# A change to a kernel

A Trainium2 kernel in raw Bass. Each change is traced through the code before it is run; then its result is given, and at the end why.

## The inputs

From the reference program:

~~~python
D_MODEL = 1024
BATCH = 1
SEQ = 512
DEPTH = 1
CHUNK = 64
N_META = 16
Q_BLOCK = 128
EPS = 1e-6
GLA_HEADS = 4
GLA_DK = 64
GLA_DV = 128
GLA_GATE_RANK = 16
GLA_TAU = 16.0
GLA_QK = GLA_HEADS * GLA_DK
GLA_VW = GLA_HEADS * GLA_DV
MLA_HEADS = 4
MLA_Q_RANK = 256
MLA_KV_RANK = 128
MLA_NOPE = 128
MLA_ROPE = 64
MLA_V = 128
MLA_OUT = MLA_HEADS * MLA_V
ROPE_BASE = 10000.0
D_MIX = GLA_VW + MLA_OUT
IN_WIDTHS = (GLA_QK, GLA_QK, GLA_VW, GLA_VW, GLA_GATE_RANK, MLA_Q_RANK, MLA_KV_RANK, MLA_ROPE)
D_IN = sum(IN_WIDTHS)
N_GROUPS = 8
EXPERTS_PER_GROUP = 8
N_EXPERTS = N_GROUPS * EXPERTS_PER_GROUP
TOP_K = 2
D_EXPERT = 512
MOE_BLOCK = 128
HG_HEADS = 8
HG_DK = 64
HG_DV = 64
HG_WIDTH = HG_HEADS * HG_DK
CONV_WIDTH = 512
CONV_K = 3
N_BRANCH = 2
PEER_HEADS = 8
PEER_NKEYS = 128
PEER_N = PEER_NKEYS * PEER_NKEYS
PEER_QDIM = 256
PEER_HALF = PEER_QDIM // 2
PEER_TOPK = 16
PEER_BLOCK = 128
IN_SPLITS = [HG_WIDTH] * 4 + [CONV_WIDTH] * 3 + [N_BRANCH * D_MODEL]
def setup_inputs(seed=0):
    out = dict(first_inputs(seed))
    for name, value in second_inputs(seed + 1).items():
        if name != "x":
            out[name + "_2"] = value
    return out
def setup_inputs(seed=0):
    import zlib
    import numpy as np
    out = dict(_drawn_inputs(seed))
    spreads = {}
    factors = {'mla_q_norm': 4.65,
     'mla_kv_norm': 3.791,
     'router_group_b': 11.61,
     'router_expert_b': 12.656,
     'hg_lb_logits_2': 4.142,
     'hg_out_norm_g_2': 12.171,
     'norm_final_g_2': 23.859,
     'gla_b_a': 3.236,
     'gla_out_norm': 6.238,
     'ffn_norm': 3.574,
     'norm_ffn_g_2': 10.805}
    for name, (base, spread) in spreads.items():
        noise = np.random.default_rng([zlib.crc32(name.encode()), seed]).standard_normal(out[name].shape)
        drawn = base * np.exp(spread * noise) if base else spread * noise
        out[name] = __import__('jax').numpy.asarray(drawn.astype(out[name].dtype))
    for name, factor in factors.items():
        out[name] = (out[name] * factor).astype(out[name].dtype)
    return out
~~~

## The kernel

This version passes the check below. Parts that the changes do not touch are left out, as marked.

~~~python
from contextlib import ExitStack
import numpy as np
import concourse.bass as bass
from concourse import mybir
F32 = mybir.dt.float32
U32 = mybir.dt.uint32
I32 = mybir.dt.int32
ACT = mybir.ActivationFunctionType
ALU = mybir.AluOpType
AX = mybir.AxisListType
P = 128
D = 1024
KD = D // P
SEQ = 512
META = 16
L = META + SEQ
NT = SEQ // P
EPS = 1e-6
CHUNK = 64
MAIN = slice(META, L)
PIECES = (slice(0, META), MAIN)
GLA_H, GLA_DK, GLA_DV, GLA_TAU, GATE_RANK = 4, 64, 128, 16.0, 16
MLA_H, NOPE, ROPE, MLA_V = 4, 128, 64, 128
N_GROUPS, PER_GROUP, D_EXPERT = 8, 8, 512
N_EXPERTS = N_GROUPS * PER_GROUP
KE = D_EXPERT // P
SLOTS = 64
SPILL = (2 * SEQ - 1) // SLOTS
MOE_BLOCKS = N_EXPERTS + SPILL + 1
HG_H, HG_D = 8, 64
# ... lines 31 to 38 stand in the diff
    at = 0
    for name, width in names:
        VEC[name] = slice(at, at + width)
        at += width
    return at
VEC_W = _vec([("mix", KD), ("ffn", KD), ("final", KD), ("mix2", KD), ("ffn2", KD), ("final2", KD),
              ("qn", 2), ("kvn", 1), ("gla_out", GLA_H), ("b_a", 2), ("hg_out", KH),
              ("lb0", KH), ("lb1", KH), ("conv", 3 * KH)])
class Chain:
    def __init__(self, engine, sem):
        self.engine, self.sem, self.n = engine, sem, 0
    def __call__(self, instruction):
        self.n += 1
        instruction.then_inc(self.sem, 1)
        self.engine.wait_ge(self.sem, self.n)
class Core:
    def __init__(self, nc, stack):
        self.nc, self.stack = nc, stack
        self.psum = stack.enter_context(nc.psum_tensor("psum", [P, 8, 512], F32))
        self.sems = []
    def sem(self, name):
        self.sems.append(self.nc.alloc_semaphore(name=name))
        return self.sems[-1]
# ... lines 62 to 65 left out
    def sb(self, name, shape, dt=F32):
        return self.stack.enter_context(self.nc.sbuf_tensor("sb_" + name, shape, dt))
    def stage(self, name):
        return Stage(self, name)
class Stage:
    def __init__(self, core, name):
        self.core, self.name = core, name
# ... lines 73 to 77 left out
    def sb(self, name, shape, dt=F32):
        return self.stack.enter_context(self.core.nc.sbuf_tensor(f"{self.name}_{name}", shape, dt))
    def sem(self, name):
        return self.core.sem(f"{self.name}_{name}")
def norm(core, name, src, dst, gain, dim, pieces=(slice(0, SEQ),)):
    nc, ps = core.nc, core.psum
    nk = src.shape[1]
    width = src.shape[2]
    with core.stage(name) as st:
        sq = st.sb("sq", [P, nk, width])
        mean = st.sb("mean", [P, width])
        inv = st.sb("inv", [P, width])
        rs = st.sb("rs", [P, width])
        sq_ready, ss_ready = st.sem("sq"), st.sem("ss")
        inv_ready, rs_ready, own = st.sem("inv"), st.sem("rs"), st.sem("own")
        with nc.Block() as block:
            @block.scalar
            def _(act):
                for k in range(nk):
                    act.activation(sq[:, k], src[:, k], ACT.Square).then_inc(sq_ready, 1)
                act.wait_ge(inv_ready, 1)
                act.activation(rs[:], inv[:], ACT.Sqrt).then_inc(rs_ready, 1)
            @block.tensor
            def _(pe):
                for k in range(nk):
                    pe.wait_ge(sq_ready, k + 1)
                    for b, c in enumerate(pieces):
                        last = nc.tensor.matmul(ps[:, b, 0:c.stop - c.start], core.ones[:], sq[:, k, c],
                                                start=k == 0, stop=k == nk - 1)
                last.then_inc(ss_ready, 1)
            @block.vector
            def _(dve):
# ... lines 110 to 114 left out
                dve.reciprocal(inv[:], mean[:]).then_inc(inv_ready, 1)
# ... lines 116 to 119 left out
def project(core, name, w, rhs, n_tiles, pieces, finish, on_vector=False):
    nc, ps = core.nc, core.psum
    nk = rhs.shape[1]
    U = 4
    turns = n_tiles // U
    assert n_tiles % U == 0
    with core.stage(name) as st:
        wb = st.sb("w", [P, U, nk, P])
        w_ready = [st.sem(f"w{u}") for u in range(U)]
        summed = [st.sem(f"sum{u}") for u in range(U)]
        out_free = [st.sem(f"free{u}") for u in range(U)]
        with nc.Block() as block:
            @block.sync
            def _(sp):
                with sp.Fori(0, turns) as t:
                    for u in range(U):
                        sp.wait_ge(summed[u], t)
                        sp.dma_start(wb[:, u], w[t * U + u]).then_inc(w_ready[u], 16)
            @block.tensor
            def _(pe):
                with pe.Fori(0, turns) as t:
                    for u in range(U):
# ... lines 142 to 147 left out
                        last.then_inc(summed[u], 1)
            def empty(engine):
                with engine.Fori(0, turns) as t:
                    for u in range(U):
                        engine.wait_ge(summed[u], t + 1)
# ... lines 153 to 157 left out
                def _(dve):
                    empty(dve)
            else:
                @block.scalar
                def _(act):
                    empty(act)
def setup(core, A):
    nc = core.nc
    core.h = core.sb("h", [P, KD, L])
    core.ones = core.sb("ones", [P, P])
    core.ident = core.sb("ident", [P, P])
    core.vec = core.sb("vec", [P, VEC_W])
    loaded = core.sem("setup_loaded")
    with nc.Block() as block:
        @block.sync
        def _(sp):
            sp.dma_start(core.h[:], A["xT"]).then_inc(loaded, 16)
            sp.dma_start(core.vec[:], A["vectors"]).then_inc(loaded, 16)
            sp.dma_start(core.ident[:], A["ident"]).then_inc(loaded, 16)
            sp.wait_ge(loaded, 48)
        @block.gpsimd
        def _(pool):
            pool.memset(core.ones[:], 1.0)
def by_token(core, name, w, xn, out, tiles, extra=None):
    nc, ps = core.nc, core.psum
    nk, width = w.shape[1], w.shape[2]
    with core.stage(name) as st:
        wb = st.sb("w", [P, nk, width])
        w_ready, summed, copied = st.sem("w"), st.sem("sum"), st.sem("copied")
# ... lines 187 to 191 left out
            def _(sp):
                sp.dma_start(wb[:], w).then_inc(w_ready, 16)
                if extra:
                    sp.dma_start(xw[:], extra[0]).then_inc(w_ready, 16)
# ... lines 196 to 210 left out
            def _(act):
                for j, (i, c0, n) in enumerate(tiles):
                    act.wait_ge(summed, j + 1)
                    act.activation(out[0:n, i], ps[0:n, i, 0:width], ACT.Copy)
                if extra:
                    act.wait_ge(summed, len(tiles) + 1)
                    for b, c in enumerate(extra[2]):
                        act.activation(extra[1][:, c], ps[0:m, 6 + b, 0:c.stop - c.start], ACT.Copy)
def gla(core, A, zT, v, a_low, y):
    nc, ps, vec, ident = core.nc, core.psum, core.vec, core.ident
    PAIRS, NC = 2, SEQ // CHUNK
    with core.stage("gla") as st:
# ... lines 223 to 231 left out
        loaded, gate_ps, lsig, decay = st.sem("loaded"), st.sem("gate"), st.sem("lsig"), st.sem("decay")
        acts, dves, logit_ready = st.sem("acts"), st.sem("dves"), st.sem("logit")
        b_ready, e_ready, k_ready = st.sem("b"), st.sem("e"), st.sem("k")
        kt_ps, kt_ready, u_ps, state_ready = st.sem("ktps"), st.sem("kt"), st.sem("u"), st.sem("state")
        s_ps, s_ready, o_ps = st.sem("sps"), st.sem("s"), st.sem("o")
        sq_ready, ss_ps, rs_ready, inv_ready, silu_ready = (
            st.sem(n) for n in ("sq", "ss", "rs", "inv", "silu"))
# ... lines 239 to 241 left out
        with nc.Block() as block:
            @block.sync
            def _(sp):
                sp.dma_start(wa2[:], A["w_a2"]).then_inc(loaded, 16)
                sp.dma_start(reset[:], A["reset"]).then_inc(loaded, 16)
                sp.dma_start(mask[:], A["chunk_causal"]).then_inc(loaded, 16)
# ... lines 248 to 323 left out
            def _(dve):
# ... lines 325 to 356 left out
                for p in range(PAIRS):
                    dve.wait_ge(u_ps, p + 1)
                    step(dve.tensor_copy(state[:, p, 0], update_at(0)))
                    for j in range(1, NC):
                        end = META + j * CHUNK - 1
# ... lines 362 to 386 left out
    nc, ps, vec, ident = core.nc, core.psum, core.vec, core.ident
# ... lines 388 to 400 left out
        loaded, q_ps, q_out, k_ps, k_out, v_ps, v_out = (st.sem(n) for n in ("ld", "qp", "qo", "kp", "ko", "vp", "vo"))
        r_ps, dves = st.sem("rp"), st.sem("dv")
        with nc.Block() as block:
            @block.sync
            def _(sp):
                for dst, src in ((wq, "w_qb"), (wkv, "w_kvb"), (cs, "rope_cos"), (sn, "rope_sin"), (rot, "rope_rot")):
                    sp.dma_start(dst[:], A[src]).then_inc(loaded, 16)
# ... lines 408 to 437 left out
            def _(act):
                for m in range(6):
                    act.wait_ge(q_ps, m + 1)
                    act.activation(q[:, m], ps[:, m % 2], ACT.Copy).then_inc(q_out, 1)
                for i in range(NT + 1):
                    n = P if i < NT else META
                    act.wait_ge(v_ps, i + 1)
                    act.activation(v[0:n, i], ps[0:n, 4 + i % 2], ACT.Copy).then_inc(v_out, 1)
# ... lines 446 to 464 left out
        stat = st.sb("stat", [P, 4, 16])
        s_ps, s_free, mx, ex, pn, t_ps, t_out, o_ps, o_out, dves2 = (
            st.sem(n) for n in ("s", "sf", "mx", "ex", "pn", "tp", "to", "op", "oo", "d2"))
# ... lines 468 to 565 left out
def route(core, A, t, T_rows, slot_tok, slots_u, gates, block_tok, spill):
    nc, ps, ident = core.nc, core.psum, core.ident
    NB = MOE_BLOCKS
    NS = SPILL + 1
# ... lines 570 to 572 left out
        tri, io, tok = st.sb("tri", [P, P]), st.sb("iota", [P, N_EXPERTS]), st.sb("tok", [P, NT], U32)
# ... lines 574 to 577 left out
        e8, ei = st.sb("e8", [P, NT, 8]), st.sb("ei", [P, NT, 8], U32)
        gd, gone = st.sb("gd", [P, NT, 8]), st.sb("gone", [P, NT, 8])
        gsum, gp = st.sb("gsum", [P, NT]), st.sb("gp", [P, NT])
        prod, el = st.sb("prod", [P, NT, PER_GROUP, N_GROUPS]), st.sb("el", [P, NT, PER_GROUP])
        gf, ef = st.sb("gf", [P, NT]), st.sb("ef", [P, NT, 2])
        ea, eo, er = st.sb("ea", [P, NT]), st.sb("eo", [P, NT]), st.sb("er", [P, NT])
        xf = st.sb("xf", [P, 2, NT])
        pick = st.sb("pick", [P, 2, NT, N_EXPERTS])
# ... lines 586 to 589 left out
        le, ex = st.sb("le", [P, NS, N_EXPERTS]), st.sb("ex", [P, NS + 1])
        loaded, log_ps, row_ps, row_free, row_out, saved = (st.sem(n) for n in ("ld", "lg", "rp", "rf", "ro", "sv"))
        own, a_in, a_out, pick_ready, rank_ps, slot_ready, zeroed = (
            st.sem(n) for n in ("own", "ai", "ao", "pk", "rk", "sr", "zd"))
# ... lines 594 to 722 left out
def experts(core, A, T_rows, Y_rows, block_tok, spill):
    nc, ps, ident = core.nc, core.psum, core.ident
    H, F = 2, D_EXPERT
    w_gate, w_up, w_down = A["w_gate"], A["w_up"], A["w_down"]
    with core.stage("moe") as st:
        wg, wu = st.sb("wg", [P, H, KD, F]), st.sb("wu", [P, H, KD, F])
        wd = st.sb("wd", [P, H, KE, D])
        idx = [st.sb(f"idx{u}", [SLOTS, 1], U32) for u in range(H)]
# ... lines 731 to 748 left out
            pool.tensor_copy(idx[u][:], block_tok[:, column]).then_inc(S["idx"][u], 1)
# ... lines 750 to 811 left out
        TURNS = N_EXPERTS // H
        with nc.Block() as block:
            @block.sync
            def _(sp):
                with sp.Fori(0, TURNS) as t:
                    for u in range(H):
                        sp.wait_ge(S["gu"][u], t)
                        expert_weights(sp, t * H + u, u)
                        sp.wait_ge(S["dn"][u], t)
                        down_weights(sp, t * H + u, u)
# ... lines 822 to 884 left out
        with nc.Block() as block:
            @block.sync
            def _(sp):
                def body(b):
                    e = sp.value_load(spill[0:1, slice_of(b)], min_val=0, max_val=N_EXPERTS - 1)
                    sp.wait_ge(S["gu"][0], TURNS + b)
                    expert_weights(sp, e, 0)
                    sp.wait_ge(S["dn"][0], TURNS + b)
                    down_weights(sp, e, 0)
                spilled(sp, body)
            @block.gpsimd
            def _(pool):
                spilled(pool, lambda b: gather(pool, slice_of(b + N_EXPERTS), 0, b + TURNS))
            @block.tensor
            def _(pe):
                def body(b):
                    turn_tokens(pe, 0, TURNS + b, TURNS)
                    gate_up(pe, 0, TURNS + b)
                    turn_hidden(pe, 0, TURNS + b, TURNS)
                    down(pe, 0, TURNS + b, TURNS)
                spilled(pe, body)
            @block.vector
            def _(dve):
                def body(b):
                    tokens_out(dve, 0, TURNS + b)
                    hidden(dve, 0, TURNS + b)
                    hidden_out(dve, 0, TURNS + b)
                spilled(dve, body)
            @block.scalar
            def _(act):
                def body(b):
                    gate_act(act, 0, TURNS + b)
                    result_out(act, b + N_EXPERTS, 0, TURNS + b)
                n_spill = spilled(act, body)
                act.wait_ge(S["ys"][0], (n_spill + TURNS) * 16)
                act.sem_inc(gate_act_end, 1)
def slice_of(n):
    return bass.ds(n, 1)
def combine(core, Y_flat, slots_u, gates):
    nc, ps, ident = core.nc, core.psum, core.ident
    with core.stage("comb") as st:
        g = st.sb("g", [P, 2, NT, D])
        own = st.sem("own")
        got = [st.sem(f"got{n}") for n in range(2 * NT)]
        mixed, t_ps, t_out = st.sem("mixed"), st.sem("tps"), st.sem("tout")
        with nc.Block() as block:
            @block.gpsimd
            def _(pool):
                for i in range(NT):
                    for j in range(2):
                        pool.indirect_dma_start(
                            out=g[:, j, i], out_offset=None, in_=Y_flat,
                            in_offset=bass.IndirectOffsetOnAxis(ap=slots_u[:, j, i:i + 1], axis=0)
                        ).then_inc(got[2 * i + j], 16)
# ... lines 939 to 951 left out
            def _(pe):
                pe.wait_ge(mixed, NT)
                for k in range(KD):
                    for i in range(NT):
                        last = nc.tensor.transpose(ps[:, k, i * P:(i + 1) * P], g[:, 0, i, k * P:(k + 1) * P], ident[:])
                    last.then_inc(t_ps, 1)
# ... lines 958 to 971 left out
def hgrn(core, A, z, v, y):
    nc, ps, vec, ident = core.nc, core.psum, core.vec, core.ident
    NC = SEQ // CHUNK
    NL = len(LEVELS) + 1
    with core.stage("hg") as st:
# ... lines 977 to 982 left out
        F = st.sb("F", [P, 2, KH, SEQ])
        Q, K = st.sb("Q", [P, 2, KH, SEQ]), st.sb("K", [P, 2, KH, SEQ])
# ... lines 985 to 994 left out
        with nc.Block() as block:
            @block.sync
            def _(sp):
                for dst, src in ((reset, "reset_main"), (mask[:], "level_masks"), (heads[:], "head_pairs")):
                    sp.dma_start(dst, A[src]).then_inc(loaded, 16)
# ... lines 1000 to 1037 left out
            def _(dve):
# ... lines 1039 to 1075 left out
                def queries(n):
                    dve.wait_ge(f_ready, n + 1)
                    if n >= 2:
                        dve.wait_ge(s_ps, NT * (n - 1))
                    step(dve.tensor_tensor(Q[:, n % 2], q, F[:, n % 2], ALU.mult))
                    dve.sem_inc(ql, 1)
# ... lines 1082 to 1086 left out
                dve.sem_inc(k_ready, 1)
# ... lines 1088 to 1103 left out
                dve.sem_inc(state_ready, 1)
                for n in range(NL):
# ... lines 1106 to 1110 left out
                    for i in range(NT):
                        s = n * NT + i
                        dve.wait_ge(s_ps, s + 1)
                        for half in range(2):
                            dve.copy_predicated(att[:, i, half],
                                                mask[:, n:n + 1].to_broadcast([P, KH, P]),
                                                ps[:, 2 * (s % 4) + half].rearrange("p (h c) -> p h c", c=P)
                                                ).then_inc(s_out, 1)
                for p in range(KH):
                    dve.wait_ge(ss_ps, p + 1)
                    step(dve.tensor_scalar(F[:, 0, p], ps[:, 4 + p], 1.0 / HG_D, EPS, ALU.mult, ALU.add))
                    dve.reciprocal(F[:, 1, p], F[:, 0, p]).then_inc(inv_ready, 1)
# ... lines 1123 to 1129 left out
            def _(pe):
                pe.wait_ge(loaded, 48)
# ... lines 1132 to 1144 left out
                for n in range(NL):
# ... lines 1146 to 1148 left out
                    for i in range(NT):
                        s = n * NT + i
                        if s >= 4:
                            pe.wait_ge(s_out, 2 * (s - 3))
# ... lines 1153 to 1159 left out
                        last.then_inc(s_ps, 1)
                pe.wait_ge(s_out, 2 * NL * NT)
# ... lines 1162 to 1174 left out
def convolve(core, z, y):
    nc, w = core.nc, core.vec[:, VEC["conv"]]
    with core.stage("conv") as st:
        own = st.sem("own")
        with nc.Block() as block:
            @block.scalar
            def _(act):
                act.activation(z[:, 3 * KH:], z[:, 3 * KH:], ACT.Sigmoid)
# ... lines 1183 to 1195 left out
def second_mixer(core, A):
    with core.stage("mix2") as st:
# ... lines 1198 to 1208 left out
        with core.stage("mix2b") as s2:
            z = s2.sb("z", [P, 28, SEQ])
            yb = s2.sb("yb", [P, KH, SEQ])
            project(core, "in2b", A["w_in2b"], xn, 28, seq,
                    lambda act, m, acc, c: act.activation(z[:, m], acc, ACT.Copy))
            convolve(core, z, yb)
            ga, gb = z[:, 12:20], z[:, 20:28]
            project(core, "bra", A["w_bra"], ya, KD, seq,
                    lambda dve, m, acc, c: dve.tensor_tensor(ga[:, m], ga[:, m], acc, ALU.mult), on_vector=True)
            project(core, "brb", A["w_brb"], yb, KD, seq,
                    lambda dve, m, acc, c: dve.tensor_tensor(gb[:, m], gb[:, m], acc, ALU.mult), on_vector=True)
            with core.nc.Block() as block:
                @block.vector
# ... lines 1222 to 1260 stand in the diff
                    for n in range(HS):
# ... lines 1262 to 1520 stand in the diff
        setup(core, A)
        first_mixer(core, A)
        first_ffn(core, A)
        core.recycle()
        second_mixer(core, A)
# ... lines 1526 to 1534 left out
def constants():
# ... lines 1536 to 1547 left out
    rot = np.zeros((P, P), np.float32)
# ... lines 1549 to 1551 left out
            rot[b + half + d, b + d] = -1.0
            rot[b + d, b + half + d] = 1.0
    c["rope_rot"] = rot
    c["reset_main"] = np.broadcast_to(starts[MAIN], (P, SEQ))
    masks = [(s // (2 * m) == t // (2 * m)) & (s % (2 * m) < m) & (t % (2 * m) >= m) for m in LEVELS] + [s == t]
# ... lines 1557 to 1563 stand in the diff
    return c
def lay_out(i):
    a = dict(constants())
    h = np.concatenate([i["meta_tokens"], i["x"][0]], axis=0)
    a["xT"] = h.T.reshape(KD, P, L).transpose(1, 0, 2)
    w = i["w_in"][0]
    kr = w[:, 1936:2000]
    a["w_in"] = _tiles(np.concatenate([w[:, 0:512], w[:, 1024:1536], w[:, 1552:1936], kr, kr], axis=1))
# ... lines 1572 to 1584 left out
    a["w_up"] = i["expert_w_up"][0].reshape(N_EXPERTS, P, KD, D_EXPERT)
    a["w_down"] = i["expert_w_down"][0].reshape(N_EXPERTS, P, KE, D)
    w = i["w_in_2"][0]
    a["w_in2a"] = _tiles(np.concatenate([w[:, 0:1024], w[:, 1536:2048]], axis=1))
    a["w_v2"] = _rows(w[:, 1024:1536])
    a["w_in2b"] = _tiles(w[:, 2048:])
    a["w_bra"] = _tiles(i["w_branch_hg_2"][0])
    a["w_brb"] = _tiles(i["w_branch_conv_2"][0])
    a["w_out2"] = _tiles(i["w_out_2"][0])
# ... lines 1594 to 1601 stand in the diff
            "b_a": i["gla_b_a"][0], "hg_out": i["hg_out_norm_g_2"][0],
            "lb0": i["hg_lb_logits_2"][0], "lb1": i["hg_lb_logits_2"][1], "conv": i["conv_w_2"][0].reshape(-1)}
    a["vectors"] = np.concatenate([_cols(vecs[n]) for n in VEC], axis=1)
    return a
def kernel(**inputs):
    import concourse.bacc as _bacc
    from concourse.bass_utils import run_bass_kernel_spmd as _run
    nc = _bacc.Bacc("TRN2", target_bir_lowering=False, num_devices=1)
    laid = lay_out({k: np.asarray(v) for k, v in inputs.items()})
    arrays, args = {}, {}
    for name, a in laid.items():
# ... lines 1613 to 1620 stand in the diff
~~~

## The check

Each version is built for the chip and then run in the instruction-level simulator with its race detector on. The run must end, and the outputs must be finite and agree with the reference within bounds. A version can fail by a data race, a semaphore race, a deadlock, NaN or inf, wrong values, a read of memory that it has not written, or a refusal by the build. The simulator fills memory that was never written with NaN and refuses most reads of bytes that still belong to an earlier tile.

## Change 1, to the kernel above

~~~diff
--- before.py
+++ after.py
@@ -31,8 +31,7 @@
 HG_W = HG_H * HG_D
 KH = HG_W // P
 PEER_H, NKEYS, TOPK = 8, 128, 16
-GROUP = 8
-N_PASS = NKEYS // GROUP
+RING = 14
 LEVELS = (32, 16, 8, 4, 2, 1)
 VEC = {}
 def _vec(names):
@@ -1222,39 +1221,67 @@
                 def _(dve):
                     dve.tensor_tensor(ga, ga, gb, ALU.add)
             add_projection(core, "out2", A["w_out2"], ga)
-def retrieve(core, A, q, which):
+def peer(core, A, ring, q, hn, out):
     nc, ps, ident = core.nc, core.psum, core.ident
     HS, H, K = 2 * PEER_H, PEER_H, TOPK
     LOW = -3.0e38
-    with core.stage("top") as st:
-        keys = st.sb("keys", [P, HS, NKEYS])
+    HEADS, SLOTS_N, BATCH = NT * PEER_H, RING, 4
+    PICKS = H * K
+    with core.stage("peer") as st:
+        keys = ring[:, 7].rearrange("p (n c) -> p n c", c=NKEYS)
         io = st.sb("iota", [P, K])
-        sc, sc2 = st.sb("sc", [P, 2, HS, NKEYS]), st.sb("sc2", [P, HS, NKEYS])
-        val, idx = st.sb("val", [P, HS, K]), st.sb("idx", [P, HS, K], U32)
-        idf = st.sb("idf", [P, HS, K])
-        cand, cand2 = st.sb("cand", [P, H, K * K]), st.sb("cand2", [P, H, K * K])
-        top, pos = st.sb("top", [P, H, K]), st.sb("pos", [P, H, K], U32)
-        part, pf = st.sb("part", [P, 2, H, K], U32), st.sb("pf", [P, 2, H, K])
-        hit = st.sb("hit", [P, H, K, K])
-        found = st.sb("found", [P, 3, H, K])
-        ex, sums = st.sb("ex", [P, H, K]), st.sb("sums", [P, 2, H])
-        loaded, own, s_ps, s_out, free, e_in, e_out, res, t_ps, t_out = (
-            st.sem(n) for n in ("ld", "own", "sp", "so", "fr", "ei", "eo", "res", "tp", "to"))
+        gain = st.sb("gain", [P, D])
+        hr = st.sb("hr", [P, NT, D])
+        sc, sc2 = st.sb("sc", [P, NT, HS, NKEYS]), st.sb("sc2", [P, 2, NKEYS])
+        val, idx = st.sb("val", [P, 2, K]), st.sb("idx", [P, 2, K], U32)
+        idf = st.sb("idf", [P, 2, K])
+        cand, cand2 = st.sb("cand", [P, K * K]), st.sb("cand2", [P, K * K])
+        top, pos = st.sb("top", [P, K]), st.sb("pos", [P, K], U32)
+        part, pf = st.sb("part", [P, 2, K], U32), st.sb("pf", [P, 2, K])
+        hit, found = st.sb("hit", [P, K, K]), st.sb("found", [P, 2, K])
+        which = st.sb("which", [P, K])
+        ex, sums = st.sb("ex", [P, 2, K]), st.sb("sums", [P, HEADS, 2])
+        pick = st.sb("pick", [P, NT, PICKS], U32)
+        gate, dots, acts, mix = (st.sb(n, [P, NT, PICKS]) for n in ("gate", "dots", "acts", "mix"))
+        diag = st.sb("diag", [P, 2, BATCH, P])
+        stat = st.sb("stat", [P, NT, 4])
+        res = st.sb("res", [P, D])
+        (loaded, own, s_ps, s_out, r_ps, r_out, picked, e_in, e_out, dotted, gelued, mixed, diagonal, spent, summed, squared,
+         meaned, rooted, done) = (
+            st.sem(n) for n in ("ld", "own", "sp", "so", "rp", "ro", "pick", "ei", "eo", "dot", "gelu", "mix", "diag",
+                                "spent", "sum", "sq", "mean", "root", "done"))
+        landed = [st.sem(f"row{n}") for n in range(SLOTS_N)]
+        saved = st.sem("saved")
+        BATCHES = NT * PICKS // BATCH
+        def place(b):
+            return b * BATCH // PICKS, b * BATCH % PICKS
         with nc.Block() as block:
             @block.sync
             def _(sp):
-                sp.dma_start(keys[:], A["keys"]).then_inc(loaded, 16)
+                sp.dma_start(keys, A["keys"]).then_inc(loaded, 16)
                 sp.dma_start(io[:], A["iota16"]).then_inc(loaded, 16)
-            def turn(pe, i):
-                pe.wait_ge(res, i + 1)
-                if i >= 1:
-                    pe.wait_ge(t_out, i)
-                for n in range(3):
-                    last = nc.tensor.transpose(ps[:, 4, n * P:(n + 1) * P], found[:, n].rearrange("p h k -> p (h k)"), ident[:])
-                last.then_inc(t_ps, 1)
+                sp.dma_start(gain[:], A["final2_rows"]).then_inc(loaded, 16)
+                for i in range(NT):
+                    sp.wait_ge(done, i + 1)
+                    sp.dma_start(out[i], res[:]).then_inc(saved, 16)
+                sp.wait_ge(saved, 16 * NT)
+            @block.gpsimd
+            def _(pool):
+                for n in range(NT * PICKS):
+                    i, j, slot = n // PICKS, n % PICKS, n % SLOTS_N
+                    if n % K == 0:
+                        pool.wait_ge(picked, n // K + 1)
+                    if n == 0:
+                        pool.wait_ge(s_ps, NT)
+                        pool.wait_ge(r_ps, NT)
+                    if n >= SLOTS_N:
+                        pool.wait_ge(spent, n - SLOTS_N + 1)
+                    pool.indirect_dma_start(out=ring[:, slot], out_offset=None, in_=A["peer_uv"],
+                                            in_offset=bass.IndirectOffsetOnAxis(ap=pick[:, i, j:j + 1], axis=0)
+                                            ).then_inc(landed[slot], 16)
             @block.tensor
             def _(pe):
-                pe.wait_ge(loaded, 32)
+                pe.wait_ge(loaded, 48)
                 for i in range(NT):
                     if i >= 1:
                         pe.wait_ge(s_out, i)
@@ -1262,259 +1289,159 @@
                         last = nc.tensor.matmul(ps[:, n // 4, (n % 4) * P:(n % 4 + 1) * P], q[:, n, i * P:(i + 1) * P],
                                                 keys[:, n], start=True, stop=True)
                     last.then_inc(s_ps, 1)
-                    if i >= 1:
-                        turn(pe, i - 1)
-                turn(pe, NT - 1)
+                    if i >= 2:
+                        pe.wait_ge(r_out, 2 * i - 2)
+                    for k in range(KD):
+                        last = nc.tensor.transpose(ps[:, 4 + 2 * (i % 2) + k // 4, (k % 4) * P:(k % 4 + 1) * P],
+                                                   hn[:, k, i * P:(i + 1) * P], ident[:])
+                    last.then_inc(r_ps, 1)
+                pe.wait_ge(s_out, NT)
+                pe.wait_ge(r_out, 2 * NT)
+                for b in range(BATCHES):
+                    i, j0 = place(b)
+                    bank = 2 * (i % 2)
+                    if j0 == 0:
+                        if i >= 2:
+                            pe.wait_ge(done, i - 1)
+                        for k in range(KD):
+                            nc.tensor.matmul(ps[:, bank + k // 4, (k % 4) * P:(k % 4 + 1) * P],
+                                             core.h[:, k, META + i * P:META + (i + 1) * P], ident[:],
+                                             start=k % 4 == 0, stop=False, skip_group_check=True)
+                    pe.wait_ge(diagonal, BATCH * (b + 1))
+                    for x in range(BATCH):
+                        slot = (b * BATCH + x) % SLOTS_N
+                        end = j0 + x == PICKS - 1
+                        for c in range(2):
+                            last = nc.tensor.matmul(ps[:, bank + c], diag[:, b % 2, x], ring[:, slot, D + 512 * c:D + 512 * (c + 1)],
+                                                    start=False, stop=end, skip_group_check=True)
+                        last.then_inc(spent, 1)
             @block.scalar
             def _(act):
-                def scores_out(i):
+                for i in range(NT):
                     act.wait_ge(s_ps, i + 1)
-                    if i >= 2:
-                        act.wait_ge(free, i - 1)
-                    act.activation(sc[:, i % 2], ps[:, 0:4].rearrange("p b (n c) -> p (b n) c", c=P), ACT.Copy).then_inc(s_out, 1)
-                scores_out(0)
-                for i in range(NT):
-                    if i + 1 < NT:
-                        scores_out(i + 1)
-                    act.wait_ge(e_in, i + 1)
-                    act.activation(ex[:], ex[:], ACT.Exp).then_inc(e_out, 1)
-                    act.wait_ge(t_ps, i + 1)
-                    act.activation(which[:, :, i * P:(i + 1) * P],
-                                   ps[:, 4, 0:3 * P].rearrange("p (n c) -> p n c", c=P), ACT.Copy).then_inc(t_out, 1)
+                    act.activation(sc[:, i], ps[:, 0:4].rearrange("p b (n c) -> p (b n) c", c=P), ACT.Copy).then_inc(s_out, 1)
+                    act.wait_ge(r_ps, i + 1)
+                    for c in range(2):
+                        act.activation(hr[:, i, 512 * c:512 * (c + 1)], ps[:, 4 + 2 * (i % 2) + c], ACT.Copy).then_inc(r_out, 1)
+                def exponentials(g):
+                    act.wait_ge(e_in, g + 1)
+                    act.activation(ex[:, g % 2], ex[:, g % 2], ACT.Exp, accum_out=sums[:, g, 0:1]).then_inc(e_out, 1)
+                def gelu(b):
+                    i, j = place(b)
+                    act.wait_ge(dotted, BATCH * (b + 1))
+                    act.activation(acts[:, i, j:j + BATCH], dots[:, i, j:j + BATCH], ACT.Gelu).then_inc(gelued, 1)
+                def diagonals(b):
+                    i, j = place(b)
+                    act.wait_ge(mixed, b + 1)
+                    if b >= 2:
+                        act.wait_ge(spent, BATCH * (b - 1))
+                    for x in range(BATCH):
+                        act.activation(diag[:, b % 2, x], ident[:], ACT.Copy, scale=mix[:, i, j + x:j + x + 1]).then_inc(diagonal, 1)
+                def squares(i):
+                    act.wait_ge(spent, PICKS * (i + 1))
+                    if i >= 1:
+                        act.wait_ge(saved, 16 * i)
+                    act.activation(res[:].rearrange("p (b c) -> p b c", b=2),
+                                   ps[:, 2 * (i % 2):2 * (i % 2) + 2], ACT.Square, accum_out=stat[:, i, 0:1]).then_inc(squared, 1)
+                    act.wait_ge(meaned, i + 1)
+                    act.activation(stat[:, i, 3:4], stat[:, i, 2:3], ACT.Sqrt).then_inc(rooted, 1)
+                per = K // BATCH
+                for g in range(3):
+                    exponentials(g)
+                for b in range(BATCHES):
+                    gelu(b)
+                    if b >= 1:
+                        diagonals(b - 1)
+                    if b % per == per - 1 and b // per + 3 < HEADS:
+                        exponentials(b // per + 3)
+                    if b * BATCH % PICKS == BATCH and b > BATCH:
+                        squares(b * BATCH // PICKS - 1)
+                diagonals(BATCHES - 1)
+                squares(NT - 1)
             @block.vector
             def _(dve):
                 step = Chain(dve, own)
-                dve.wait_ge(loaded, 32)
+                dve.wait_ge(loaded, 48)
                 def best(values, places, src, spare):
                     step(dve.max(values[:, 0:8], src))
                     dve.max_index(places[:, 0:8], values[:, 0:8], src)
                     step(dve.match_replace(out=spare, in_to_replace=values[:, 0:8], in_values=src, imm_value=LOW))
                     step(dve.max(values[:, 8:16], spare))
                     step(dve.max_index(places[:, 8:16], values[:, 8:16], spare))
-                for i in range(NT):
-                    dve.wait_ge(s_out, i + 1)
-                    for n in range(HS):
-                        best(val[:, n], idx[:, n], sc[:, i % 2, n], sc2[:, n])
-                    dve.sem_inc(free, 1)
-                    pair = val[:].rearrange("p (h s) k -> p h s k", s=2)
-                    for h in range(H):
-                        step(dve.tensor_tensor(cand[:, h].rearrange("p (a b) -> p a b", b=K),
-                                               pair[:, h, 0].unsqueeze(2).to_broadcast([P, K, K]),
-                                               pair[:, h, 1].unsqueeze(1).to_broadcast([P, K, K]), ALU.add))
-                    for h in range(H):
-                        best(top[:, h], pos[:, h], cand[:, h], cand2[:, h])
-                    step(dve.tensor_tensor(ex[:], top[:], top[:, :, 0:1].to_broadcast([P, H, K]), ALU.subtract))
+                def retrieve(g):
+                    i, h = g // H, g % H
+                    if h == 0:
+                        dve.wait_ge(s_out, i + 1)
+                    for s in range(2):
+                        best(val[:, s], idx[:, s], sc[:, i, 2 * h + s], sc2[:, s])
+                    step(dve.tensor_tensor(cand[:].rearrange("p (a b) -> p a b", b=K),
+                                           val[:, 0].unsqueeze(2).to_broadcast([P, K, K]),
+                                           val[:, 1].unsqueeze(1).to_broadcast([P, K, K]), ALU.add))
+                    best(top[:], pos[:], cand[:], cand2[:])
+                    step(dve.tensor_tensor(ex[:, g % 2], top[:], top[:, 0:1].to_broadcast([P, K]), ALU.subtract))
                     dve.sem_inc(e_in, 1)
                     step(dve.tensor_copy(idf[:], idx[:]))
                     step(dve.tensor_scalar(part[:, 0], pos[:], 4, None, ALU.logical_shift_right))
                     step(dve.tensor_scalar(part[:, 1], pos[:], K - 1, None, ALU.bitwise_and))
                     step(dve.tensor_copy(pf[:], part[:]))
-                    if i >= 1:
-                        dve.wait_ge(t_ps, i)
-                    of = idf[:].rearrange("p (h s) k -> p h s k", s=2)
                     for s in range(2):
-                        step(dve.tensor_tensor(hit[:], pf[:, s].unsqueeze(3).to_broadcast([P, H, K, K]),
-                                               io[:].unsqueeze(1).unsqueeze(1).to_broadcast([P, H, K, K]), ALU.is_equal))
-                        step(dve.tensor_tensor(hit[:], hit[:], of[:, :, s].unsqueeze(2).to_broadcast([P, H, K, K]), ALU.mult))
+                        step(dve.tensor_tensor(hit[:], pf[:, s].unsqueeze(2).to_broadcast([P, K, K]),
+                                               io[:].unsqueeze(1).to_broadcast([P, K, K]), ALU.is_equal))
+                        step(dve.tensor_tensor(hit[:], hit[:], idf[:, s].unsqueeze(1).to_broadcast([P, K, K]), ALU.mult))
                         step(dve.tensor_reduce(found[:, s], hit[:], AX.X, ALU.add))
-                    dve.wait_ge(e_out, i + 1)
-                    step(dve.tensor_reduce(sums[:, 0], ex[:], AX.X, ALU.add))
-                    step(dve.reciprocal(sums[:, 1], sums[:, 0]))
-                    step(dve.tensor_tensor(found[:, 2], ex[:], sums[:, 1].unsqueeze(2).to_broadcast([P, H, K]), ALU.mult))
-                    dve.sem_inc(res, 1)
-def spread_gates(core, A, which, G):
-    nc, ps = core.nc, core.psum
-    TB, HALF = 64, 8
-    ROUNDS = TB // (2 * HALF)
-    STORES = SEQ // TB
-    with core.stage("spread") as st:
-        io = st.sb("iota", [P, NKEYS])
-        one, two = st.sb("one", [P, 2, HALF, NKEYS]), st.sb("two", [P, 2, HALF, NKEYS])
-        cols = st.sb("cols", [P, 2, HALF])
-        gs = st.sb("gs", [P, 2, NKEYS, TB])
-        loaded, carried = st.sem("ld"), st.sem("carried")
-        made1, made2, prod, copied, colsem = ([st.sem(f"{n}{u}") for u in range(2)] for n in ("m1", "m2", "pr", "cp", "co"))
-        stored = [st.sem(f"sd{u}") for u in range(2)]
-        def rounds(engine, body, after=None):
-            with engine.Fori(0, STORES // 2) as o:
-                for b in range(2):
-                    with engine.Fori(0, ROUNDS) as r:
-                        for u in range(2):
-                            body(o, b, r, u, (o * 2 + b) * ROUNDS + r)
-                    if after:
-                        after(o, b)
-        with nc.Block() as block:
-            @block.sync
-            def _(sp):
-                sp.dma_start(io[:], A["iota128"]).then_inc(loaded, 16)
-                with sp.Fori(0, STORES // 2) as o:
-                    for b in range(2):
-                        for u in range(2):
-                            sp.wait_ge(copied[u], (o * 2 + b + 1) * (2 * ROUNDS))
-                        sp.dma_start(G[:, :, bass.ds(o * 2 + b, 1)].rearrange("g n t x -> n (t g) x"),
-                                     gs[:, b].rearrange("p (g k) t -> p g (k t)", k=GROUP)).then_inc(stored[b], 16)
-                for b in range(2):
-                    sp.wait_ge(stored[b], 16 * (STORES // 2))
-            @block.vector
-            def _(dve):
-                dve.wait_ge(loaded, 16)
-                def body(o, b, r, u, n):
-                    dve.wait_ge(prod[u], n)
-                    for x in range(HALF):
-                        t = n * (2 * HALF) + (u * HALF + x)
-                        last = dve.tensor_scalar(one[:, u, x], io[:], which[:, 0, bass.ds(t, 1)],
-                                                 which[:, 2, bass.ds(t, 1)], ALU.is_equal, ALU.mult)
-                    last.then_inc(made1[u], 1)
-                rounds(dve, body)
-            @block.gpsimd
-            def _(pool):
-                pool.wait_ge(loaded, 16)
-                def body(o, b, r, u, n):
-                    pool.wait_ge(made2[u], n)
-                    pool.wait_ge(prod[u], n)
-                    pool.tensor_copy(cols[:, u], which[:, 1, bass.ds(n * (2 * HALF) + u * HALF, HALF)]).then_inc(colsem[u], 1)
-                    pool.wait_ge(colsem[u], n + 1)
-                    pool.sem_inc(carried, 1)
-                    for x in range(HALF):
-                        last = pool.tensor_scalar(two[:, u, x], io[:], cols[:, u, x:x + 1], None, ALU.is_equal)
-                    last.then_inc(made2[u], 1)
-                rounds(pool, body)
-            @block.tensor
-            def _(pe):
-                def body(o, b, r, u, n):
-                    pe.wait_ge(made1[u], n + 1)
-                    pe.wait_ge(made2[u], n + 1)
-                    pe.wait_ge(copied[u], n * 2)
-                    for x in range(HALF):
-                        last = nc.tensor.matmul(ps[:, 2 * u + x // 4, (x % 4) * P:(x % 4 + 1) * P], two[:, u, x], one[:, u, x],
-                                                start=True, stop=True)
-                    last.then_inc(prod[u], 1)
-                rounds(pe, body)
-            @block.scalar
-            def _(act):
-                def body(o, b, r, u, n):
-                    act.wait_ge(prod[u], n + 1)
-                    act.wait_ge(stored[b], o * 16)
+                    step(dve.scalar_tensor_tensor(out=which[:], in0=found[:, 0], scalar=float(NKEYS), in1=found[:, 1],
+                                                  op0=ALU.mult, op1=ALU.add))
+                    dve.tensor_copy(pick[:, i, h * K:(h + 1) * K], which[:]).then_inc(picked, 1)
+                    dve.wait_ge(e_out, g + 1)
+                    step(dve.reciprocal(sums[:, g, 1:2], sums[:, g, 0:1]))
+                    step(dve.tensor_scalar(gate[:, i, h * K:(h + 1) * K], ex[:, g % 2], sums[:, g, 1:2], None, ALU.mult))
+                def products(b):
+                    i, j0 = place(b)
+                    for x in range(BATCH):
+                        n = b * BATCH + x
+                        dve.wait_ge(landed[n % SLOTS_N], 16 * (n // SLOTS_N + 1))
+                        dve.tensor_tensor_reduce(ring[:, n % SLOTS_N, 0:D], ring[:, n % SLOTS_N, 0:D], hr[:, i], 1.0, 0.0, ALU.mult, ALU.add,
+                                                 dots[:, i, j0 + x:j0 + x + 1]).then_inc(dotted, 1)
+                def mixing(b):
+                    i, j = place(b)
+                    dve.wait_ge(gelued, b + 1)
+                    dve.tensor_tensor(mix[:, i, j:j + BATCH], acts[:, i, j:j + BATCH], gate[:, i, j:j + BATCH],
+                                      ALU.mult).then_inc(mixed, 1)
+                def finish(i):
+                    dve.wait_ge(squared, i + 1)
+                    step(dve.tensor_scalar(stat[:, i, 1:2], stat[:, i, 0:1], 1.0 / D, EPS, ALU.mult, ALU.add))
+                    step(dve.reciprocal(stat[:, i, 2:3], stat[:, i, 1:2]))
+                    dve.sem_inc(meaned, 1)
+                    dve.wait_ge(rooted, i + 1)
                     for c in range(2):
-                        act.activation(gs[:, b, :, bass.ds(r * (2 * HALF) + (u * HALF + 4 * c), 4)],
-                                       ps[:, 2 * u + c].rearrange("p (t n) -> p n t", n=NKEYS), ACT.Copy).then_inc(copied[u], 1)
-                rounds(act, body)
-def peer(core, A, hn, G):
-    nc, ps = core.nc, core.psum
-    SLOTS_U, TB = 4, 64
-    TURNS = N_PASS // 2
-    with core.stage("dense") as st:
-        ub = st.sb("u", [P, SLOTS_U, KD, P])
-        vb = st.sb("v", [P, 2, GROUP, D])
-        gb = st.sb("g", [P, 2, SEQ // TB, GROUP, TB])
-        ab = st.sb("a", [P, 2, GROUP, SEQ])
-        u_ready = [st.sem(f"ur{n}") for n in range(SLOTS_U)]
-        summed = [st.sem(f"su{n}") for n in range(SLOTS_U)]
-        gelus = [st.sem(f"ge{n}") for n in range(SLOTS_U)]
-        v_ready, g_ready, gated, outs = ([st.sem(f"{n}{b}") for b in range(2)] for n in ("vr", "gr", "ga", "ou"))
-        added = [st.sem(f"ad{n}") for n in range(4)]
-        def u_products(pe, t, b):
-            for j in range(GROUP):
-                n = t * 4 + (2 * b + j // SLOTS_U)
-                s = j % SLOTS_U
-                pe.wait_ge(u_ready[s], n * 16 + 16)
-                pe.wait_ge(gelus[s], n)
-                for k in range(KD):
-                    last = nc.tensor.matmul(ps[:, s], ub[:, s, k], hn[:, k], start=k == 0, stop=k == KD - 1)
-                last.then_inc(summed[s], 1)
-        def v_products(pe, t, b):
-            pe.wait_ge(v_ready[b], t * 16 + 16)
-            pe.wait_ge(gated[b], t * GROUP + GROUP)
-            for m in range(KD):
-                pe.wait_ge(added[m % 4], t * 4 + (2 * b + m // 4))
-                for j in range(GROUP):
-                    last = nc.tensor.matmul(ps[:, 4 + m % 4], vb[:, b, j, m * P:(m + 1) * P], ab[:, b, j],
-                                            start=j == 0, stop=j == GROUP - 1)
-                last.then_inc(outs[b], 1)
-        def gelu(act, t, b):
-            act.wait_ge(outs[b], t * KD)
-            for j in range(GROUP):
-                n = t * 4 + (2 * b + j // SLOTS_U)
-                act.wait_ge(summed[j % SLOTS_U], n + 1)
-                act.activation(ab[:, b, j], ps[:, j % SLOTS_U], ACT.Gelu).then_inc(gelus[j % SLOTS_U], 1)
-        def gate(dve, t, b):
-            dve.wait_ge(g_ready[b], t * 16 + 16)
-            for j in range(GROUP):
-                n = t * 4 + (2 * b + j // SLOTS_U)
-                dve.wait_ge(gelus[j % SLOTS_U], n + 1)
-                a = ab[:, b, j].rearrange("p (s t) -> p s t", t=TB)
-                dve.tensor_tensor(a, a, gb[:, b, :, j], ALU.mult).then_inc(gated[b], 1)
-        def add(dve, t, b):
-            for m in range(KD):
-                dve.wait_ge(outs[b], t * KD + (m + 1))
-                dve.tensor_tensor(core.h[:, m, MAIN], core.h[:, m, MAIN], ps[:, 4 + m % 4], ALU.add).then_inc(added[m % 4], 1)
-        with nc.Block() as block:
-            @block.sync
-            def _(sp):
-                with sp.Fori(0, TURNS) as t:
-                    for b in range(2):
-                        for j in range(GROUP):
-                            s = j % SLOTS_U
-                            sp.wait_ge(summed[s], t * 4 + (2 * b + j // SLOTS_U))
-                            sp.dma_start(ub[:, s], A["peer_u"][(t * 2 + b) * GROUP + j]).then_inc(u_ready[s], 16)
-            @block.gpsimd
-            def _(pool):
-                with pool.Fori(0, TURNS) as t:
-                    for b in range(2):
-                        pool.wait_ge(gated[b], t * GROUP)
-                        pool.dma_start(gb[:, b], G[t * 2 + b].rearrange("n t (k x) -> n t k x", x=TB)
-                                       ).then_inc(g_ready[b], 16)
-                        pool.wait_ge(outs[b], t * KD)
-                        pool.dma_start(vb[:, b], A["peer_v"][t * 2 + b]).then_inc(v_ready[b], 16)
-            @block.tensor
-            def _(pe):
-                u_products(pe, 0, 0)
-                with pe.Fori(0, TURNS - 1) as t:
-                    u_products(pe, t, 1)
-                    v_products(pe, t, 0)
-                    u_products(pe, t + 1, 0)
-                    v_products(pe, t, 1)
-                u_products(pe, TURNS - 1, 1)
-                v_products(pe, TURNS - 1, 0)
-                v_products(pe, TURNS - 1, 1)
-            @block.scalar
-            def _(act):
-                with act.Fori(0, TURNS) as t:
-                    for b in range(2):
-                        gelu(act, t, b)
-            @block.vector
-            def _(dve):
-                gate(dve, 0, 0)
-                with dve.Fori(0, TURNS - 1) as t:
-                    gate(dve, t, 1)
-                    add(dve, t, 0)
-                    gate(dve, t + 1, 0)
-                    add(dve, t, 1)
-                gate(dve, TURNS - 1, 1)
-                add(dve, TURNS - 1, 0)
-                add(dve, TURNS - 1, 1)
+                        last = dve.scalar_tensor_tensor(out=res[:, 512 * c:512 * (c + 1)], in0=ps[:, 2 * (i % 2) + c],
+                                                        scalar=stat[:, i, 3:4], in1=gain[:, 512 * c:512 * (c + 1)],
+                                                        op0=ALU.mult, op1=ALU.mult)
+                    step(last)
+                    dve.sem_inc(done, 1)
+                per = K // BATCH
+                for g in range(3):
+                    retrieve(g)
+                dve.wait_ge(r_out, 2 * NT)
+                for b in range(BATCHES):
+                    products(b)
+                    if b >= 1:
+                        mixing(b - 1)
+                    if b % per == per - 1 and b // per + 3 < HEADS:
+                        retrieve(b // per + 3)
+                    if b * BATCH % PICKS == 2 * BATCH and b > 2 * BATCH:
+                        finish(b * BATCH // PICKS - 1)
+                mixing(BATCHES - 1)
+                finish(NT - 1)
 def second_ffn(core, A, out):
-    nc = core.nc
-    G = nc.dram_tensor("gate_rows", (N_PASS, NKEYS, SEQ // 64, GROUP * 64), F32, kind="Internal").ap()
     with core.stage("ffn2") as st:
-        hn = st.sb("hn", [P, KD, SEQ])
+        ring = st.sb("ring", [P, RING, 2 * D])
+        q = ring[:, 8:12].rearrange("p s (a c) -> p (s a) c", c=SEQ)
+        hn = ring[:, 12:14].rearrange("p s (a c) -> p (s a) c", c=SEQ)
         norm(core, "n5", core.h[:, :, MAIN], hn, core.vec[:, VEC["ffn2"]], D)
-        with core.stage("ffn2w") as s2:
-            which = s2.sb("which", [P, 3, SEQ])
-            with core.stage("ffn2q") as s3:
-                q = s3.sb("q", [P, 2 * PEER_H, SEQ])
-                project(core, "query", A["w_query"], hn, 2 * PEER_H, (slice(0, SEQ),),
-                        lambda act, m, acc, c: act.activation(q[:, m], acc, ACT.Copy))
-                retrieve(core, A, q, which)
-            spread_gates(core, A, which, G)
-        peer(core, A, hn, G)
-        norm(core, "n6", core.h[:, :, MAIN], hn, core.vec[:, VEC["final2"]], D)
-        saved = st.sem("saved")
-        with nc.Block() as block:
-            @block.sync
-            def _(sp):
-                sp.dma_start(out, hn[:]).then_inc(saved, 16)
-                sp.wait_ge(saved, 16)
+        project(core, "query", A["w_query"], hn, 2 * PEER_H, (slice(0, SEQ),),
+                lambda act, m, acc, c: act.activation(q[:, bass.ds(m, 1)].rearrange("p o c -> p (o c)"), acc, ACT.Copy))
+        peer(core, A, ring, q, hn, out)
 def program(nc, A, out):
     with ExitStack() as stack:
         core = Core(nc, stack)
@@ -1557,7 +1484,6 @@
     c["level_masks"] = np.stack(masks, axis=1).astype(np.uint32)
     c["head_pairs"] = (s // HG_D == t // HG_D).astype(np.float32)
     c["iota16"] = np.broadcast_to(np.arange(TOPK, dtype=np.float32), (P, TOPK))
-    c["iota128"] = np.broadcast_to(np.arange(NKEYS, dtype=np.float32), (P, NKEYS))
     c["before"] = (s < t).astype(np.float32)
     c["iota"] = np.broadcast_to(np.arange(N_EXPERTS, dtype=np.float32), (P, N_EXPERTS))
     c["tokens"] = np.arange(SEQ, dtype=np.uint32).reshape(NT, P).T
@@ -1594,8 +1520,8 @@
     a["w_query"] = _tiles(i["peer_w_query_2"][0])
     keys = np.stack([i["peer_keys1_2"][0], i["peer_keys2_2"][0]], axis=1)
     a["keys"] = keys.transpose(3, 0, 1, 2).reshape(P, 2 * PEER_H, NKEYS)
-    a["peer_u"] = i["peer_u_2"][0].reshape(NKEYS, P, KD, P).transpose(0, 3, 2, 1)
-    a["peer_v"] = i["peer_v_2"][0].reshape(N_PASS, GROUP, P, D).transpose(0, 2, 1, 3)
+    a["peer_uv"] = np.concatenate([i["peer_u_2"][0], i["peer_v_2"][0]], axis=1)
+    a["final2_rows"] = np.broadcast_to(i["norm_final_g_2"], (P, D))
     vecs = {"mix": i["mix_norm"][0], "ffn": i["ffn_norm"][0], "final": i["final_norm"],
             "mix2": i["norm_mix_g_2"][0], "ffn2": i["norm_ffn_g_2"][0], "final2": i["norm_final_g_2"],
             "qn": i["mla_q_norm"][0], "kvn": i["mla_kv_norm"][0], "gla_out": i["gla_out_norm"][0],
@@ -1613,8 +1539,8 @@
         a = np.ascontiguousarray(a)
         arrays[f"in_{name}"] = a
         args[name] = nc.dram_tensor(f"in_{name}", a.shape, mybir.dt.from_np(a.dtype), kind="ExternalInput").ap()
-    out = nc.dram_tensor("out_dram", (P, KD, SEQ), F32, kind="ExternalOutput").ap()
+    out = nc.dram_tensor("out_dram", (NT, P, D), F32, kind="ExternalOutput").ap()
     program(nc, args, out)
     r = _run(nc, [arrays], core_ids=[0])
     got = r.results[0]["out_dram"]
-    return np.ascontiguousarray(np.asarray(got).transpose(2, 1, 0).reshape(1, SEQ, D))
+    return np.ascontiguousarray(np.asarray(got).reshape(1, SEQ, D))
~~~

### Trace

**1. The diff, hunk by hunk.**
- Constants: `GROUP` and `N_PASS` go, `RING = 14` arrives.
- `retrieve`, `spread_gates` and the dense `peer` go. The new `peer` has `ring` [P,14,2048], views `keys` (slot 7), `q` (8..11) and `hn` (12, 13), 34 semaphores and PSUM banks 0..7.
- SP loads three tables and stores `res` four times. Pool issues 512 row gathers.
- PE does scores (banks 0..3), row transposes (4..7), then residual plus expert sums (banks 0/1 or 2/3).
- ACT does copies, Exp, Gelu, diagonals, Square and Sqrt. DVE does top-k, dot products, mixing and the final norm.
- `second_ffn` allocates the ring. `iota128` goes; `peer_uv` and `final2_rows` arrive; the output becomes (NT,P,D).

**2. Space.** Ring: 14·2048·4 = 114688. Peer stage:
- iota 64, gain 4096, hr 16384, sc 32768, sc2 1024: 54336.
- val, idx, idf 384; cand pair 2048; top, pos 128; part, pf 256: 57152.
- hit 1024, found 128, which 64, ex 128, sums 256: 58752.
- pick 2048, four gate tensors 8192, diag 4096, stat 64, res 4096: 77248.

Core: h 16896, ones and ident 1024, vec 81·4 = 324, giving 18244. The total is 210180. The Trainium skill's SBUF page gives 224 − 16, or about 208 KiB. The margin is about 2,600 bytes, enough for small padding. Any other persistent tensor would be in unseen lines.

**3. Views of the ring.** `q`: 4·2048 = 16·512. `hn`: 2·2048 = 8·512. `keys`: 2048 = 16·128. All are contiguous merges. Do gathers overwrite live operands? Slots 7..13 are hit by n = 7..13, and at n = 0 Pool already waits `s_ps` ≥ 4 and `r_ps` ≥ 4, after the last score matmul and the last `hn` transpose. The keys load precedes them through `loaded` 48. The views are dead by then.

**4. Opening PE/ACT loops.** PE i=1 waits `s_out` 1 before reusing banks 0..3. i=2 waits `r_out` 2 for banks 4, 5; i=3 waits `r_out` 4 for banks 6, 7. ACT copies i after `s_ps` i+1 and `r_ps` i+1, with two `r_out` increments each. Before accumulation PE waits `s_out` 4 and `r_out` 8. No bank is shared at once.

**5. Retrieval for g=0.** `s_out` 1 guards `sc[:,0]`. In `best` the first `max_index` has no wait, but the stepped `match_replace` follows it in the FIFO queue and writes only the spare, so the next dependent read comes after both. `ex` is stepped, then `e_in`. `hit` [P,16,16] compares `pf` with `io`, multiplies by `idf` along the last axis, and reduces to [P,16]. `which` = 128·first + second, at most 16383, exact in fp32. The old layout had partition = second index and block = first index, so the row number agrees with `peer_uv`. `ex[:, g%2]` is reused at g+2, after DVE waited `e_out` and stepped the gate.

**6. Gathers and ring reuse.** n=14 waits `spent` 1; n=511 waits `spent` 498. Does `spent` also cover DVE's use of the slot? DVE's `dotted` leads to `gelued`, `mixed`, `diagonal`, then PE's matmul and `spent`, so yes. DVE writes 0:D of the slot and PE reads D:2D. `landed[slot]` expects 16·(n//14+1), and the next DMA on it starts only after the previous one was consumed, so two DMAs never fill one count together.

**7. Can 14 slots starve the lag?** `products(b)` needs gather 4b+3, which needs `spent` 4b−10, thus batch b−3. By then DVE has done `mixing(b-2)`, and ACT can run `gelu(b-1)` and `diagonals(b-2)` without `products(b)`. `diagonals(b-3)` waits `spent` 4(b−4), an older batch. No cycle at b=3 (gather 15 needs spent 2) or at b=127 (gather 511 needs 498, in batch 124). For picks, n=48 waits `picked` 4 from `retrieve(3)` at b=3; gather 15 needs only head 0. The last head, 31, is retrieved at b=115.

**8. ACT and DVE interleaving.** At b=3 DVE does products 3, mixing 2, retrieve 3; ACT does gelu 3, diagonals 2, exponentials 3. The orders match. At b=33 ACT runs `squares(0)`: `spent` 128 needs batch 31, whose diagonals were issued at b=32. It then waits `meaned` 1. DVE goes through mixing(33), which needs `gelued` 34, already made before squares; products(34) need spent 126, also met. Then `finish(0)` runs. The same holds for b=65/66 and 97/98. At the end come `diagonals(127)`, `squares(3)`, `mixing(127)`, `finish(3)`: mixing needs only gelu 127.

**9. Accumulation.** For each token tile, k=0 and k=4 carry `start`, clearing their banks; k=1..3 and 5..7 find clear bits and overwrite, as the PSUM page describes. Then every column is marked and each diagonal matmul adds [P,512]. `core.h` as stationary with `ident` gives [token, feature], so the residual is included. PE tile 2 waits `done` 1 before clearing banks 0, 1; tile 3 waits `done` 2. Do ACT's Square and DVE's final read collide? DVE waits `squared` and `rooted`, and PE is then on the other pair.

**10. `diag`, `res`, `stat`.** `diag[:, b%2]` is rewritten after `spent` 4(b−1), that is batches 0..b−2. `squares(i)` waits `saved` 16i before overwriting `res`. SP stores after `done`, which follows a step on the second half; the first half finished earlier in FIFO order. `stat` columns are written 0 (ACT), 1 and 2 (DVE, stepped), 3 (ACT), each before its read.

**11. Operands.** `scalar_tensor_tensor` has one PSUM input. Products have two SBUF inputs starting at partition 0. Pool touches no PSUM. Diagonal scale is a [P,1] pointer, legal on ScalarE. Whether `accum_out` overwrites its target rather than adding is not stated by the Trainium skill; its page describes the accumulator as a sum over the free dimension, which is what `sums` and `stat` need. This remains a small risk.

**12. Semaphores and layout.** The old parts took 10 + 14 + 24 + 5 + 1 = 54; the new peer takes 34. `hr`, U, V and gain all use feature order k·128+p, and the output reshape (4,128,1024) to (1,512,1024) is natural. The query writer uses `bass.ds(m, 1)` flattened to [P,512], matching the accumulator.

**13. Weighing.** No fault was found. The riskiest new access is the gather into slots aliased with `keys`, `q` and `hn`, closed by `pool.wait_ge(s_ps, NT)` and `pool.wait_ge(r_ps, NT)`, and later by `spent`. Residual risks are the margin of about 2,600 bytes and builder rules on the new calls. The forecast is a pass.

Verdict before the run: it passes the check (chance of passing: 79 in 100).

### Result

The version passed the check. It also gave the right result on a Trainium2 chip.

## Why change 1 passed

A near version deadlocked:

~~~text
DeadlockException: Deadlock detected!
simulate(): machine quiescent with 43 timeline(s) still parked — deadlock:
  core 0 I-5054: parked on SemWait { wait: SyncWait { sync_type: semaphore, id: 135, ant_name: Some("peer_done"), wait_mode: sem_ge_imm, wait_value: Some(1), wait_reg: None }, receive_overhead_ns: 0 }
  core 0 I-5160: parked on SemWait { wait: SyncWait { sync_type: semaphore, id: 130, ant_name: Some("peer_spent"), wait_mode: sem_ge_imm, wait_value: Some(13), wait_reg: None }, receive_overhead_ns: 8 }
[cut]
~~~

From that version to this one:

~~~diff
--- before.py
+++ after.py
@@ -1353,6 +1353,6 @@
                     if b >= 1:
                         diagonals(b - 1)
-                    if b % per == 0 and b >= per and b // per + 2 < HEADS:
-                        exponentials(b // per + 2)
+                    if b % per == per - 1 and b // per + 3 < HEADS:
+                        exponentials(b // per + 3)
                     if b * BATCH % PICKS == BATCH and b > BATCH:
                         squares(b * BATCH // PICKS - 1)
~~~

The easiest place to break was the interleaving of ACT and DVE around the top-k heads. At b=3 DVE runs `products(3)`, `mixing(2)`, then `retrieve(3)`, which near its end meets `dve.wait_ge(e_out, g + 1)`, that is 4. Until ACT gives that fourth Exp, DVE cannot reach `products(4)`. ACT must therefore issue `exponentials(3)` before `gelu(4)`, which waits `dotted` 20. The printed condition `b % per == per - 1 and b // per + 3 < HEADS` does so: at b=3 ACT needs `dotted` 16 and `mixed` 3, both made before `retrieve(3)`, `spent` 4 from PE's batch 0, and `e_in` 4, which `retrieve(3)` raises before its `e_out` wait. The rule comes from the code: each engine meets its waits in program order.

The near version issued `exponentials(b // per + 2)` at b=4, behind `gelu(4)`. DVE waits `e_out` 4, ACT waits `dotted` 20: a cycle. ACT had finished `diagonals(2)`, so `spent` stopped at 12. The message agrees: the wait on `peer_spent` 13 is Pool's for gather 26 (26 − 14 + 1), and `peer_done` 1 is SP's wait for the first store. Both are downstream; the printed part of the message names neither wait of the cycle, so the ACT/DVE pair is likely from it and certain from the code.

The trace in hindsight. Step 8 decided it: it put retrieve 3 and exponentials 3 both at b=3 and matched the orders. It did not spell out the `e_out` 4 wait against `gelu(4)`, which needs `dotted` 20; that is the cycle the near version met. Step 7 closed the ring starvation correctly.

The byte total 210180, the 34 semaphores and the gather counts recount correctly. The result settles two open doubts: the build accepted the margin of about 2,600 bytes, and `accum_out` gave right values in the simulator and on the chip. The space step assumed that no further persistent tensor stood in unseen lines.

To carry over. When two engines run software-pipelined loops in step, check for each wait inside a stage that the other engine issues the matching producer before any wait on the first engine's next batch, taking the first trip where the stage appears.
